# A change to a kernel

A Trainium2 kernel in Tile. Each change is traced through the code before it is run; then its result is given, and at the end why.

## The inputs

From the reference program:

~~~python
D_MODEL = 1024
BATCH = 1
SEQ = 512
DEPTH = 1
DEC_BATCH = 8
DEC_SEQ = 1
PAST_LEN = 4096
PAGE_SIZE = 128
RET_DK = 256
RET_HEADS = D_MODEL // 256
RET_DV = 2 * RET_DK
RET_QK = RET_HEADS * RET_DK
RET_V = RET_HEADS * RET_DV
RET_CHUNK = 128
ROPE_BASE = 10000.0
GM_GROUPS = 4
GM_WIDTH = D_MODEL
GM_CG = GM_WIDTH // GM_GROUPS
GM_CHUNK = 128
D_FF = ((8 * D_MODEL // 3 + 255) // 256) * 256
EPS = 1e-6
D_IN = 2 * RET_QK + 2 * RET_V + 2 * GM_WIDTH + 2 * D_MODEL
SPLIT_IDX = (
    RET_QK,
    2 * RET_QK,
    2 * RET_QK + RET_V,
    2 * RET_QK + 2 * RET_V,
    2 * RET_QK + 2 * RET_V + GM_WIDTH,
    2 * RET_QK + 2 * RET_V + 2 * GM_WIDTH,
    2 * RET_QK + 2 * RET_V + 2 * GM_WIDTH + D_MODEL,
)
kernel_name = "retention_gmlp_hybrid_step"
_drawn_inputs = setup_inputs
def setup_inputs(seed: int = 0) -> dict:
    key = jax.random.key(seed)
    ks = jax.random.split(key, 20)
    nrm = lambda k, shape, s: jax.random.normal(k, shape, jnp.float32) * s
    return {
        "x_prompt": nrm(ks[0], (BATCH, SEQ, D_MODEL), 1.0),
        "x_sample": nrm(ks[1], (DEC_BATCH, DEC_SEQ, D_MODEL), 1.0),
        "state_ret": nrm(ks[2], (DEPTH, DEC_BATCH, RET_HEADS, RET_DK, RET_DV), 0.5),
        "norm_mix_g": 1.0 + nrm(ks[3], (DEPTH, D_MODEL), 0.05),
        "w_in": nrm(ks[4], (DEPTH, D_MODEL, D_IN), D_MODEL ** -0.5),
        "w_ret_o": nrm(ks[5], (DEPTH, RET_V, D_MODEL), RET_V ** -0.5),
        "gm_ln_g": 1.0 + nrm(ks[6], (DEPTH, GM_WIDTH), 0.05),
        "gm_ln_b": nrm(ks[7], (DEPTH, GM_WIDTH), 0.02),
        "gm_ws": nrm(ks[8], (DEPTH, GM_GROUPS, GM_CHUNK, GM_CHUNK), GM_CHUNK ** -0.5),
        "gm_bs": 1.0 + nrm(ks[9], (DEPTH, GM_GROUPS, GM_CHUNK), 0.1),
        "w_gm_o": nrm(ks[10], (DEPTH, GM_WIDTH, D_MODEL), GM_WIDTH ** -0.5),
        "w_o": nrm(ks[11], (DEPTH, D_MODEL, D_MODEL), D_MODEL ** -0.5),
        "norm_ffn_g": 1.0 + nrm(ks[12], (DEPTH, D_MODEL), 0.05),
        "w_ffn_in": nrm(ks[13], (DEPTH, D_MODEL, 2 * D_FF), D_MODEL ** -0.5),
        "w_ffn_down": nrm(ks[14], (DEPTH, D_FF, D_MODEL), D_FF ** -0.5),
        "norm_final_g": 1.0 + nrm(ks[15], (D_MODEL,), 0.05),
    }
def setup_inputs(seed=0):
    import zlib
    import numpy as np
    out = dict(_drawn_inputs(seed))
    spreads = {}
    factors = {'gm_ln_b': 2.874}
    for name, (base, spread) in spreads.items():
        noise = np.random.default_rng([zlib.crc32(name.encode()), seed]).standard_normal(out[name].shape)
        drawn = base * np.exp(spread * noise) if base else spread * noise
        out[name] = __import__('jax').numpy.asarray(drawn.astype(out[name].dtype))
    for name, factor in factors.items():
        out[name] = (out[name] * factor).astype(out[name].dtype)
    return out
~~~

## The kernel

This version passes the check below. Parts that the changes do not touch are left out, as marked.

~~~python
from contextlib import ExitStack
import concourse.bass as bass
import concourse.tile as tile
from concourse import mybir
from concourse._compat import with_exitstack
F32 = mybir.dt.float32
F32R = mybir.dt.float32r
I32 = mybir.dt.int32
AF = mybir.ActivationFunctionType
ALU = mybir.AluOpType
P = 128
D = 1024
KT = D // P
NP = 512
NS = 8
T = NP + NS
HT = T // 2
H = 4
DK = 256
DV = 512
NC = 4
G = 4
FF = 2816
NF = FF // P
PAST = 4096
EPS = 1e-6
SQW = 72
def halves(ap):
    return ap.rearrange("p (a b) -> p a b", a=2)
@with_exitstack
def step_kernel(ctx: ExitStack, tc: tile.TileContext, io):
    nc = tc.nc
# ... lines 33 to 39 stand in the diff
    psa = ctx.enter_context(tc.tile_pool(name="psa", bufs=4, space=bass.MemoryType.PSUM))
    def ttile(name):
        return tmp.tile([P, T], F32, name=name, tag="tmp")
    def pair(name):
# ... lines 44 to 49 stand in the diff
        return psa.tile([P, 512], F32, name=name, tag="aux")
    def ev(ps):
        return ps[:, :, 0:HT]
    def split(hi, lo, src, hi_eng=None, lo_eng=None):
        if hi_eng is None:
            nc.scalar.copy(out=hi, in_=src)
# ... lines 56 to 73 stand in the diff
                )
    def small_rsqrt(v, n, parts=P):
        i0 = small.tile([P, 16], I32, name="rs_i0")[:parts, 0:n]
        y = small.tile([P, 16], I32, name="rs_y")[:parts, 0:n]
        t = small.tile([P, 16], F32, name="rs_t")[:parts, 0:n]
        nc.vector.tensor_scalar(out=i0, in0=v.bitcast(I32), scalar1=1, scalar2=None, op0=ALU.logical_shift_right)
        nc.vector.tensor_scalar(out=y, in0=i0, scalar1=-1.0, scalar2=float(0x5F3759DF), op0=ALU.mult, op1=ALU.add)
        y = y.bitcast(F32)
        for _ in range(3):
            nc.vector.scalar_tensor_tensor(out=t, in0=y, scalar=-0.5, in1=y, op0=ALU.mult, op1=ALU.mult)
# ... lines 84 to 96 stand in the diff
        nc.vector.scalar_tensor_tensor(out=t, in0=y, scalar=-0.5, in1=y, op0=ALU.mult, op1=ALU.mult)
        nc.vector.tensor_tensor(out=t, in0=t, in1=v, op=ALU.mult)
# ... lines 99 to 118 stand in the diff
    def scaled_split(pr, src, g):
        nc.scalar.activation(out=pr[:, 0, :], in_=src, func=AF.Copy, scale=g)
        nc.vector.scalar_tensor_tensor(
            out=pr[:, 1, :], in0=src, scalar=g, in1=pr[:, 0, :].bitcast(F32), op0=ALU.mult, op1=ALU.subtract
        )
    ones_r = const.tile([P, P], F32R, name="ones_r")
    nc.vector.memset(ones_r.bitcast(F32), 1.0)
    ones_f = const.tile([P, P], F32, name="ones_f")
    nc.vector.memset(ones_f, 1.0)
    gains = const.tile([P, 3, KT], F32, name="gains")
# ... lines 129 to 177 stand in the diff
            w = weights(io["w_ret_o"][h, m2], 8)
            for s in range(2):
                ps = acc_psum("ps_ro")
                for j in range(NC):
                    product(ps, w, 4 * s + j, gated[j], j == 0, j == NC - 1)
                if h == 0:
                    if s == 0:
                        br.append(wide(f"br{m2}"))
                    nc.scalar.copy(out=halves(br[m2][:, s, :]), in_=ev(ps))
                else:
                    dst = halves(br[m2][:, s, :])
# ... lines 189 to 269 stand in the diff
            for d in range(2):
                for a, b in ((kh, qh), (kh, ql), (kl, qh)):
                    nc.tensor.matmul(
                        ps[:, 0:n], a[:, d, s * P : (s + 1) * P], b[:, d, s * P : NP], start=i == 0, stop=i == 5
                    )
                    i += 1
# ... lines 276 to 383 stand in the diff
            nc.gpsimd.dma_start(out=t, in_=src.partition_broadcast(P))
            return t
        lng = bload("lng", [P, D], io["lng"])
        lnb = bload("lnb", [P, D], io["lnb"])
        bst = bload("bst", [P, G * P], io["bs"])
        ws00 = bload("ws00", [P, 2 * G], io["ws00"])
        wst = gp.tile([P, G, P], F32, name="wst")
        nc.gpsimd.dma_start(out=wst, in_=io["wsT"])
        nc.gpsimd.affine_select(
            out=wst, in_=wst, compare_op=ALU.is_ge, fill=0.0, base=0, pattern=[[0, G], [1, P]], channel_multiplier=-1
        )
        wsh = gp.tile([P, G, P], F32R, name="wsh")
        wsl = gp.tile([P, G, P], F32R, name="wsl")
        split(wsh, wsl, wst)
        gvt = [flat(wide(f"gvt{c}")) for c in range(NC)]
        gvs = gp.tile([NS, D], F32, name="gvs")
        for j in range(KT):
            pv = z_tile(56 + j, "ps_gv")
            t = ttile("gvf")
            nc.vector.tensor_tensor(out=halves(t), in0=ev(pv), in1=halves(rstd), op=ALU.mult)
            nc.scalar.activation(out=t, in_=t, func=AF.Gelu_apprx_tanh)
            ps = aux("ps_gvt")
            for c in range(NC):
                nc.tensor.transpose(out=ps[:, c * P : (c + 1) * P], in_=t[:, c * P : (c + 1) * P], identity=ident)
            ps2 = aux("ps_gvs")
            nc.tensor.matmul(ps2[0:NS, 0:P], t[:, NP:T], ident, start=True, stop=True)
            for c in range(NC):
# ... lines 411 to 417 stand in the diff
            mv = small.tile([P, 2], F32, name="mv", bufs=2)
            for i in range(2):
                nc.vector.bn_stats(out=st[:parts, i, :], in_=v[:, i * 512 : (i + 1) * 512])
            nc.vector.bn_aggr(out=mv[:parts], in_=st[:parts].rearrange("p a b -> p (a b)"))
            ve = small.tile([P, 1], F32, name="ve", bufs=2)
            nc.vector.tensor_scalar(out=ve[:parts], in0=mv[:parts, 1:2], scalar1=EPS, scalar2=None, op0=ALU.add)
            r = small_rsqrt(ve[:parts], 1, parts)
            nc.vector.tensor_scalar(
                out=v, in0=v, scalar1=mv[:parts, 0:1], scalar2=r, op0=ALU.subtract, op1=ALU.mult
# ... lines 427 to 436 stand in the diff
            for j2 in range(2):
                ps = aux("ps_mix")
                for jj in range(4):
                    j = 4 * j2 + jj
                    fs = slice(j * P, (j + 1) * P)
                    for n, (a, b) in enumerate(((hi, wsh), (hi, wsl), (lo, wsh))):
                        nc.tensor.matmul(
                            ps[:, jj * P : (jj + 1) * P], a[:, fs], b[:, j // 2, :], start=n == 0, stop=n == 2
                        )
                for i in range(2):
                    g = 2 * j2 + i
                    nc.vector.tensor_tensor(
                        out=mixed[g][:, :, c * P : (c + 1) * P],
                        in0=ps[:, i * 256 : (i + 1) * 256].rearrange("p (a t) -> p a t", a=2),
                        in1=bst[:, g * P : (g + 1) * P].unsqueeze(1).to_broadcast([P, 2, P]), op=ALU.add,
                    )
        ps = aux("ps_gst")
        for j in range(KT):
            nc.tensor.matmul(
                ps[:, j * NS : (j + 1) * NS], gvs[:, j * P : (j + 1) * P], ident[0:NS, 0:NS], start=True, stop=True
            )
        for j in range(KT):
            g = j // 2
            nc.vector.tensor_scalar(
                out=mixed[g][:, j % 2, NP:T], in0=ps[:, j * NS : (j + 1) * NS], scalar1=ws00[:, g : g + 1],
                scalar2=ws00[:, G + g : G + g + 1], op0=ALU.mult, op1=ALU.add,
            )
        gm = []
        for j in range(KT):
            pu = z_tile(48 + j, "ps_gu")
            u = ttile("gu")
            nc.vector.tensor_tensor(out=halves(u), in0=ev(pu), in1=halves(rstd), op=ALU.mult)
            nc.scalar.activation(out=u, in_=u, func=AF.Gelu_apprx_tanh)
            nc.gpsimd.tensor_tensor(out=u, in0=u, in1=mixed[j // 2][:, j % 2, :], op=ALU.mult)
            pr = pair(f"gm{j}")
            split(pr[:, 0, :], pr[:, 1, :], u)
            gm.append(pr)
# ... lines 474 to 487 stand in the diff
        ps = acc_psum("ps_gm")
        for kt in range(KT):
            product(ps, w, kt, gm[kt], kt == 0, kt == KT - 1)
        s = ttile("ms")
        nc.vector.tensor_tensor(out=halves(s), in0=ev(ps), in1=halves(sg[i // 2][:, i % 2, :]), op=ALU.mult)
        nc.gpsimd.tensor_tensor(out=s, in0=s, in1=br[i // 2][:, i % 2, :], op=ALU.add)
        pr = pair(f"m{i}")
        split(pr[:, 0, :], pr[:, 1, :], s)
        mm.append(pr)
    hs = []
    hg = []
    sq = const.tile([P, T], F32, name="sq")
    for i in range(KT):
        xt = ttile("xr")
        nc.sync.dma_start(out=xt, in_=io["xT"][i * P : (i + 1) * P, :])
        w = weights(io["w_o"][i], KT)
        ps = acc_psum("ps_wo")
        for kt in range(KT):
            product(ps, w, kt, mm[kt], kt == 0, kt == KT - 1)
        if i % 2 == 0:
            hs.append(wide(f"h{i // 2}"))
        hi = hs[i // 2][:, i % 2, :]
        nc.vector.tensor_tensor(out=halves(hi), in0=ev(ps), in1=halves(xt), op=ALU.add)
        pr = pair(f"hg{i}")
        scaled_split(pr, hi, gains[:, 1, i : i + 1])
        hg.append(pr)
        add_square(sq, hi, i == 0)
    def ffn_tile(m, name):
        w = weights(io["w_ffn_in"][m], KT)
        ps = acc_psum(name)
        for kt in range(KT):
            product(ps, w, kt, hg[kt], kt == 0, kt == KT - 1)
        return ps
    fp = ctx.enter_context(tc.tile_pool(name="fp", bufs=1))
    rstd = const.tile([P, T], F32, name="rstd")
    act = []
# ... lines 524 to 530 stand in the diff
        nc.scalar.activation(out=a, in_=a, func=AF.Silu)
        pu = ffn_tile(NF + i, "ps_fu")
        b = ttile("fb")
        nc.vector.tensor_tensor(out=halves(b), in0=ev(pu), in1=halves(rstd), op=ALU.mult)
        nc.gpsimd.tensor_tensor(out=a, in0=a, in1=b, op=ALU.mult)
# ... lines 536 to 560 stand in the diff
    import concourse.bacc as bacc
    from concourse.bass_utils import run_bass_kernel_spmd
    f = np.float32
    a = {k: np.asarray(v) for k, v in inputs.items()}
    def blocks(w, kt):
        k, m = w.shape
        return np.ascontiguousarray(w.reshape(kt, P, m // P, P).transpose(2, 1, 0, 3)).reshape(m // P, P, kt * P)
    arrays = {
        "xT": np.ascontiguousarray(np.concatenate([a["x_prompt"][0], a["x_sample"][:, 0]], 0).T),
        "st": np.ascontiguousarray(a["state_ret"][0]),
        "w_in": blocks(a["w_in"][0], KT),
        "w_ret_o": np.ascontiguousarray(
            a["w_ret_o"][0].reshape(H, NC, P, 4, 2, P).transpose(0, 3, 2, 4, 1, 5)
        ).reshape(H, 4, P, 8 * P),
        "w_gm_o": blocks(a["w_gm_o"][0], KT),
        "w_o": blocks(a["w_o"][0], KT),
        "w_ffn_in": blocks(a["w_ffn_in"][0], KT),
        "w_ffn_down": blocks(a["w_ffn_down"][0], NF),
        "gains": np.ascontiguousarray(
            np.stack([a["norm_mix_g"][0], a["norm_ffn_g"][0], a["norm_final_g"]]).reshape(3, KT, P).transpose(2, 0, 1)
# ... lines 581 to 587 left out
    inv = (10000.0 ** (-(np.arange(DK // 2) / (DK // 2)))).astype(f)
    pos = np.concatenate([np.arange(NP), np.full(NS, PAST)]).astype(f)
    ang = (pos[None, :] * inv[:, None]).astype(np.float64)
    arrays["cos"] = np.cos(ang).astype(f)
    arrays["sin"] = np.sin(ang).astype(f)
    gam = 1.0 - 2.0 ** (-5.0 - np.arange(H))
    diff = np.arange(NP)[None, :] - np.arange(P)[:, None]
    arrays["dec"] = np.where(diff >= 0, gam[:, None, None] ** np.maximum(diff, 0)[None], 0.0).astype(f) * f(DK**-0.5)
    age = NP - 1 - (np.arange(NC)[None, None, :] * P + np.arange(P)[:, None, None])
    arrays["kdec"] = ((gam[None, :, None] ** age) * DK**-0.5).astype(f).reshape(P, H * NC)
    arrays["ident"] = np.eye(P, dtype=f)
    arrays["sel"] = np.concatenate([np.eye(NS, dtype=f)] * 2)
    outs = {"yT": (D, T), "rsp": (H, DK, DV), "rss": (NS, H, DK, DV), "gmv": (NS, D)}
# ... lines 601 to 607 stand in the diff
    return (
        np.ascontiguousarray(y[:, 0:NP].T)[None],
        np.ascontiguousarray(y[:, NP:T].T)[:, None],
        res["out_rsp"][None, None],
        res["out_rss"][None],
        res["out_gmv"][None, :, None],
    )
~~~

## The check

Each version is built for the chip and then run in the instruction-level simulator with its race detector on. The run must end, and the outputs must be finite and agree with the reference within bounds. A version can fail by a data race, a semaphore race, a deadlock, NaN or inf, wrong values, a read of memory that it has not written, or a refusal by the build. The simulator fills memory that was never written with NaN and refuses most reads of bytes that still belong to an earlier tile. Tile gives a tile its slot at its first write; tiles of one tag take their slots in the order in which the code first writes them, while other ready work may be reordered; a deadlock over slots is found when the kernel is built.

## Change 1, to the kernel above

~~~diff
--- before.py
+++ after.py
@@ -33,7 +33,7 @@
     const = ctx.enter_context(tc.tile_pool(name="const", bufs=1))
     wp = ctx.enter_context(tc.tile_pool(name="wp", bufs=2))
     big = ctx.enter_context(tc.tile_pool(name="big", bufs=NBIG))
-    tmp = ctx.enter_context(tc.tile_pool(name="tmp", bufs=7))
+    tmp = ctx.enter_context(tc.tile_pool(name="tmp", bufs=NTMP))
     small = ctx.enter_context(tc.tile_pool(name="small", bufs=3))
     dram = ctx.enter_context(tc.tile_pool(name="dram", bufs=1, space=bass.MemoryType.DRAM))
     psm = ctx.enter_context(tc.tile_pool(name="psm", bufs=2, space=bass.MemoryType.PSUM))
@@ -44,6 +44,8 @@
         return big.tile([P, 2, T], F32R, name=name, tag="big")
     def wide(name, dt=F32):
         return big.tile([P, 2, T], dt, name=name, tag="big")
+    def flat(t):
+        return t.rearrange("p a b -> p (a b)")[:, 0:D]
     def acc_psum(name):
         return psm.tile([P, 2, 512], F32, name=name, tag="mm")
     def aux(name):
@@ -56,18 +58,24 @@
         else:
             hi_eng.tensor_copy(out=hi, in_=src)
         (lo_eng or nc.vector).tensor_tensor(out=lo, in0=src, in1=hi.bitcast(F32), op=ALU.subtract)
-    def weights(src, n):
+    def weights(src, n, cuts=(), keep=False):
         raw = wp.tile([P, 8 * P], F32, name="wraw", tag="wraw", bufs=3)
-        nc.sync.dma_start(out=raw[:, 0 : n * P], in_=src)
-        hi = wp.tile([P, 8 * P], F32R, name="whi", tag="whi")
-        lo = wp.tile([P, 8 * P], F32R, name="wlo", tag="wlo")
-        split(hi[:, 0 : n * P], lo[:, 0 : n * P], raw[:, 0 : n * P])
+        if keep:
+            hi, lo = flat(wide("khi", F32R)), flat(wide("klo", F32R))
+        else:
+            hi = wp.tile([P, 8 * P], F32R, name="whi", tag="whi")
+            lo = wp.tile([P, 8 * P], F32R, name="wlo", tag="wlo")
+        at = [0, *cuts, n]
+        for a, b in zip(at, at[1:]):
+            sl = slice(a * P, b * P)
+            nc.sync.dma_start(out=raw[:, sl], in_=src[:, sl])
+            split(hi[:, sl], lo[:, sl], raw[:, sl])
         return hi, lo
-    def product(ps, w, at, x, first, last):
+    def product(ps, w, at, x, first, last, fs=(0, 1)):
         sl = slice(at * P, (at + 1) * P)
         wh, wl = w[0][:, sl], w[1][:, sl]
         for n, (a, k) in enumerate(((wh, 0), (wh, 1), (wl, 0))):
-            for f in range(2):
+            for f in fs:
                 nc.tensor.matmul(
                     ps[:, f, 0:HT], a, x[:, k, f * HT : (f + 1) * HT],
                     start=first and n == 0, stop=last and n == 2,
@@ -84,13 +92,23 @@
             nc.vector.tensor_tensor(out=t, in0=t, in1=v, op=ALU.mult)
             nc.vector.scalar_tensor_tensor(out=y, in0=t, scalar=1.5, in1=y, op0=ALU.add, op1=ALU.mult)
         return y
-    def row_rstd(out, ps):
-        y = ttile("rr_y")
-        v = ttile("rr_v")
-        t = ttile("rr_t")
+    def stile(name, dt=F32):
+        return tmp.tile([P, T], dt, name=name, tag="stat", bufs=4)
+    def rsqrt_table():
+        one = small.tile([P, 1], F32, name="one", bufs=1)
+        nc.scalar.activation(out=one, in_=ones_f[:, 0:1], func=AF.Abs_reciprocal_sqrt)
+    def newton_rstd(out, ps, scale, n):
+        y, v, t = (stile(f"rr_{x}")[:, 0:n] for x in "yvt")
+        nc.vector.tensor_scalar(out=v, in0=ps, scalar1=scale, scalar2=EPS, op0=ALU.mult, op1=ALU.add)
+        nc.scalar.activation(out=y, in_=v, func=AF.Abs_reciprocal_sqrt)
+        nc.vector.scalar_tensor_tensor(out=t, in0=y, scalar=-0.5, in1=y, op0=ALU.mult, op1=ALU.mult)
+        nc.vector.tensor_tensor(out=t, in0=t, in1=v, op=ALU.mult)
+        nc.vector.scalar_tensor_tensor(out=out, in0=t, scalar=1.5, in1=y, op0=ALU.add, op1=ALU.mult)
+    def row_rstd(out, ps, width):
+        y, v, t = (stile(f"rr_{x}") for x in "yvt")
         for f in range(2):
             nc.vector.tensor_scalar(
-                out=v[:, f * HT : (f + 1) * HT], in0=ps[f][:, 0:HT], scalar1=1.0 / D, scalar2=EPS,
+                out=v[:, f * HT : (f + 1) * HT], in0=ps[f][:, 0:HT], scalar1=1.0 / width, scalar2=EPS,
                 op0=ALU.mult, op1=ALU.add,
             )
         nc.scalar.activation(out=y, in_=v, func=AF.Abs_reciprocal_sqrt)
@@ -99,20 +117,20 @@
         nc.vector.scalar_tensor_tensor(out=out, in0=t, scalar=1.5, in1=y, op0=ALU.add, op1=ALU.mult)
     def add_square(acc, src, first):
         if first:
-            nc.gpsimd.tensor_tensor(out=acc, in0=src, in1=src, op=ALU.mult)
+            nc.scalar.activation(out=acc, in_=src, func=AF.Square)
         else:
-            q = ttile("sq")
-            nc.gpsimd.tensor_tensor(out=q, in0=src, in1=src, op=ALU.mult)
+            q = stile("sqr")
+            nc.scalar.activation(out=q, in_=src, func=AF.Square)
             nc.gpsimd.tensor_tensor(out=acc, in0=acc, in1=q, op=ALU.add)
     def row_sums(acc):
-        pr = pair("sqp")
-        split(pr[:, 0, :], pr[:, 1, :], acc)
+        pr = [stile(f"sq{x}", F32R) for x in "hl"]
+        split(pr[0], pr[1], acc)
         out = []
         for f in range(2):
             ps = aux("ps_ss")
             for k in range(2):
                 nc.tensor.matmul(
-                    ps[:, 0:HT], ones_r, pr[:, k, f * HT : (f + 1) * HT], start=k == 0, stop=k == 1
+                    ps[:, 0:HT], ones_r, pr[k][:, f * HT : (f + 1) * HT], start=k == 0, stop=k == 1
                 )
             out.append(ps)
         return out
@@ -129,49 +147,68 @@
     nc.gpsimd.dma_start(out=gains, in_=io["gains"])
     def load(name, shape, src):
         t = const.tile(shape, F32, name=name)
-        nc.gpsimd.dma_start(out=t, in_=src)
+        nc.sync.dma_start(out=t, in_=src)
         return t
     rstd = const.tile([P, T], F32, name="rstd")
     sq = const.tile([P, T], F32, name="sq")
     xg = []
-    for kt in range(KT):
-        xt = ttile("xt")
+    xs = []
+    xw = []
+    def x_tile(kt):
+        if kt % 2 == 0:
+            xw.append(wide("xw"))
+        xt = xw[-1][:, kt % 2, :]
         nc.sync.dma_start(out=xt, in_=io["xT"][kt * P : (kt + 1) * P, :])
         pr = pair(f"xg{kt}")
         scaled_split(pr, xt, gains[:, 0, kt : kt + 1])
         xg.append(pr)
-        add_square(sq, xt, kt == 0)
-    cos_r = load("cos_r", [P, T], io["cos"])
-    sin_r = load("sin_r", [P, T], io["sin"])
-    ident = load("ident", [P, P], io["ident"])
-    sel = load("sel", [2 * NS, NS], io["sel"])
-    kdec = load("kdec", [P, NC * H], io["kdec"])
-    def z_tile(m, name):
-        w = weights(io["w_in"][m], KT)
+        xs.append(xt)
+    def z_tile(m, name, w=None):
+        w = w or weights(io["w_in"][m], KT)
         ps = acc_psum(name)
         for kt in range(KT):
             product(ps, w, kt, xg[kt], kt == 0, kt == KT - 1)
         return ps
+    rsqrt_table()
+    x_tile(0)
+    w_first = [weights(io["w_in"][0], KT, (2, 4))]
+    x_tile(1)
+    x_tile(2)
+    w_first.append(weights(io["w_in"][1], KT, (4,)))
+    for kt in range(3, KT):
+        x_tile(kt)
+    for kt in range(KT):
+        add_square(sq, xs[kt], kt == 0)
+    cos_r = load("cos_r", [P, T], io["cos"])
+    sin_r = load("sin_r", [P, T], io["sin"])
+    ident = load("ident", [P, P], io["ident"])
+    kdec = load("kdec", [P, NC * H], io["kdec"])
+    sel = load("sel", [2 * NS, NS], io["sel"])
     def first_stats():
-        row_rstd(rstd, row_sums(sq))
+        row_rstd(rstd, row_sums(sq), D)
         nc.vector.tensor_tensor(out=cos_r, in0=cos_r, in1=rstd, op=ALU.mult)
         nc.vector.tensor_tensor(out=sin_r, in0=sin_r, in1=rstd, op=ALU.mult)
-    scratch = [dram.tile([NC, NS, P], F32, name=f"vscr{h}") for h in range(H)]
+    scratch = [dram.tile([NS, NC, P], F32, name=f"vscr{h}") for h in range(H)]
     br = []
-    def rotated(base, name, stats=False):
-        p1 = z_tile(base, f"{name}1")
-        if stats:
-            first_stats()
-        p2 = z_tile(base + 1, f"{name}2")
+    def rotated(base, name, first=False):
+        def turns(i, src):
+            c, s = (tmp.tile([P, T], F32, name=f"r{x}", tag="rope", bufs=4) for x in "cs")
+            nc.vector.tensor_tensor(out=halves(c), in0=src, in1=halves(cos_r), op=ALU.mult)
+            nc.vector.tensor_tensor(out=halves(s), in0=src, in1=halves(sin_r), op=ALU.mult)
+            return c, s
+        if first:
+            raw = wide("raw")
+            for i in range(2):
+                ps = z_tile(base + i, f"{name}{i}", w_first and w_first.pop(0))
+                nc.scalar.copy(out=halves(raw[:, i, :]), in_=ev(ps))
+            if name == "q":
+                first_stats()
+            (a, c), (b, d) = (turns(i, halves(raw[:, i, :])) for i in range(2))
+        else:
+            (a, c), (b, d) = (turns(i, ev(z_tile(base + i, f"{name}{i}"))) for i in range(2))
         out = wide(f"{name}f")
-        a, b = ttile("ra"), ttile("rb")
-        nc.vector.tensor_tensor(out=halves(a), in0=ev(p1), in1=halves(cos_r), op=ALU.mult)
-        nc.vector.tensor_tensor(out=halves(b), in0=ev(p2), in1=halves(sin_r), op=ALU.mult)
-        nc.gpsimd.tensor_tensor(out=out[:, 0, :], in0=a, in1=b, op=ALU.subtract)
-        a, b = ttile("rc"), ttile("rd")
-        nc.vector.tensor_tensor(out=halves(a), in0=ev(p1), in1=halves(sin_r), op=ALU.mult)
-        nc.vector.tensor_tensor(out=halves(b), in0=ev(p2), in1=halves(cos_r), op=ALU.mult)
-        nc.gpsimd.tensor_tensor(out=out[:, 1, :], in0=a, in1=b, op=ALU.add)
+        nc.gpsimd.tensor_tensor(out=out[:, 0, :], in0=a, in1=d, op=ALU.subtract)
+        nc.gpsimd.tensor_tensor(out=out[:, 1, :], in0=c, in1=b, op=ALU.add)
         return out
     def gate_out(h, gated):
         for m2 in range(KT // 2):
@@ -189,81 +226,49 @@
                     nc.vector.tensor_tensor(out=dst, in0=ev(ps), in1=dst, op=ALU.add)
     def head(h, prev, dec, qst):
         gamma = 1.0 - 2.0 ** (-5 - h)
-        dtab = const.tile([P, NP], F32, name="dtab", bufs=2)
-        nc.gpsimd.dma_start(out=dtab, in_=io["dec"][h])
-        qf = rotated(2 * h, "q", stats=h == 0)
+        qf = rotated(2 * h, "q", first=h == 0)
         qh, ql = wide("qh", F32R), wide("ql", F32R)
         split(qh[:, :, 0:NP], ql[:, :, 0:NP], qf[:, :, 0:NP])
-        for d in range(2):
-            for b in range(NS):
-                c = qst[:, d, b, b : b + NS + 1 : NS]
-                nc.vector.tensor_copy(out=c[:, 0:1], in_=qf[:, d, NP + b : NP + b + 1])
-                nc.vector.tensor_tensor(
-                    out=c[:, 1:2], in0=qf[:, d, NP + b : NP + b + 1], in1=c[:, 0:1].bitcast(F32), op=ALU.subtract
-                )
+        qs_hi, qs_lo = (
+            qst[:, :, i : i + (NS - 1) * (SQW + 1) + 1 : SQW + 1] for i in (0, NS)
+        )
+        nc.vector.tensor_copy(out=qs_hi, in_=qf[:, :, NP:T])
+        nc.vector.tensor_tensor(out=qs_lo, in0=qf[:, :, NP:T], in1=qs_hi.bitcast(F32), op=ALU.subtract)
         if prev is not None:
-            gate_out(h - 1, prev)
-        kf = rotated(8 + 2 * h, "k")
+            prev.stats()
+        kf = rotated(8 + 2 * h, "k", first=h == 0)
         kh, kl = wide("kh", F32R), wide("kl", F32R)
         split(kh[:, :, 0:NP], kl[:, :, 0:NP], kf[:, :, 0:NP])
         ks = small.tile([P, 2, NS], F32, name="ks", bufs=2)
-        nc.vector.tensor_scalar(
-            out=ks, in0=kf[:, :, NP:T], scalar1=DK**-0.5, scalar2=None, op0=ALU.mult
-        )
+        nc.vector.tensor_scalar(out=ks, in0=kf[:, :, NP:T], scalar1=DK**-0.5, scalar2=None, op0=ALU.mult)
+        dtab = const.tile([P, NP], F32, name="dtab")
+        nc.sync.dma_start(out=dtab, in_=io["dec"][h])
         kth, ktl = wide("kth", F32R), wide("ktl", F32R)
-        for c2 in range(2):
-            ps = aux("ps_kt")
-            for cc in range(2):
-                c = 2 * c2 + cc
-                for d in range(2):
-                    nc.tensor.transpose(
-                        out=ps[:, cc * DK + d * P : cc * DK + (d + 1) * P],
-                        in_=kf[:, d, c * P : (c + 1) * P], identity=ident,
+        def keys_by_token():
+            for c2 in range(2):
+                ps = aux("ps_kt")
+                for cc in range(2):
+                    c = 2 * c2 + cc
+                    for d in range(2):
+                        nc.tensor.transpose(
+                            out=ps[:, cc * DK + d * P : cc * DK + (d + 1) * P],
+                            in_=kf[:, d, c * P : (c + 1) * P], identity=ident,
+                        )
+                for cc in range(2):
+                    c = 2 * c2 + cc
+                    src = ps[:, cc * DK : (cc + 1) * DK]
+                    dst = slice(cc * DK, (cc + 1) * DK)
+                    g = kdec[:, h * NC + c : h * NC + c + 1]
+                    nc.scalar.activation(out=kth[:, c2, dst], in_=src, func=AF.Copy, scale=g)
+                    nc.vector.scalar_tensor_tensor(
+                        out=ktl[:, c2, dst], in0=src, scalar=g, in1=kth[:, c2, dst].bitcast(F32),
+                        op0=ALU.mult, op1=ALU.subtract,
                     )
-            for cc in range(2):
-                c = 2 * c2 + cc
-                src = ps[:, cc * DK : (cc + 1) * DK]
-                dst = slice(cc * DK, (cc + 1) * DK)
-                g = kdec[:, h * NC + c : h * NC + c + 1]
-                nc.scalar.activation(out=kth[:, c2, dst], in_=src, func=AF.Copy, scale=g)
-                nc.vector.scalar_tensor_tensor(
-                    out=ktl[:, c2, dst], in0=src, scalar=g, in1=kth[:, c2, dst].bitcast(F32),
-                    op0=ALU.mult, op1=ALU.subtract,
-                )
-        vt = [wide(f"vt{i}", F32R) for i in range(4)]
-        vs = small.tile([P, NC, NS], F32, name="vs", bufs=2)
-        for j in range(NC):
-            pv = z_tile(16 + 4 * h + j, "ps_v")
-            vf = ttile("vf")
-            nc.vector.tensor_tensor(out=halves(vf), in0=ev(pv), in1=halves(rstd), op=ALU.mult)
-            nc.vector.tensor_copy(out=vs[:, j, :], in_=vf[:, NP:T])
-            ps = aux("ps_vt")
-            for c in range(NC):
-                nc.tensor.transpose(out=ps[:, c * P : (c + 1) * P], in_=vf[:, c * P : (c + 1) * P], identity=ident)
-            for c2 in range(2):
-                src = ps[:, c2 * 256 : (c2 + 1) * 256].rearrange("p (a b) -> p a b", a=2)
-                hi = vt[2 * c2][:, :, j * P : (j + 1) * P]
-                lo = vt[2 * c2 + 1][:, :, j * P : (j + 1) * P]
-                split(hi, lo, src)
-        def vtile(c, k):
-            return vt[2 * (c // 2) + k][:, c % 2, 0:DV]
-        ps = aux("ps_vs")
-        nc.tensor.matmul(ps[0 : NC * NS, 0:P], vs.rearrange("p j b -> p (j b)"), ident, start=True, stop=True)
-        vrow = small.tile([NC * NS, P], F32, name="vrow", bufs=2)
-        nc.scalar.copy(out=vrow, in_=ps[0 : NC * NS, 0:P])
-        nc.gpsimd.dma_start(out=scratch[h].rearrange("j b c -> (j b) c"), in_=vrow)
         sch = wide("sch", F32R), wide("sch2", F32R)
         scl = wide("scl", F32R), wide("scl2", F32R)
         def score(s, k):
-            t = (sch, scl)[k]
-            if s == 0:
-                return t[0][:, 0, 0:512]
-            if s == 1:
-                return t[0][:, 1, 0:384]
-            if s == 2:
-                return t[1][:, 0, 0:256]
-            return t[1][:, 1, 0:128]
-        for s in range(NC):
+            return (sch, scl)[k][s // 2][:, s % 2, 0 : NP - s * P]
+        def scores(s):
             n = NP - s * P
             ps = aux("ps_sc")
             i = 0
@@ -276,108 +281,160 @@
             st = ttile("sct")
             nc.vector.tensor_tensor(out=st[:, 0:n], in0=ps[:, 0:n], in1=dtab[:, 0:n], op=ALU.mult)
             split(score(s, 0), score(s, 1), st[:, 0:n])
+        vt = [wide(f"vt{i}", F32R) for i in range(4)]
+        vs = small.tile([P, NC, NS], F32, name="vs", bufs=2)
+        def vtile(c, k):
+            return vt[2 * (c // 2) + k][:, c % 2, 0:DV]
+        def value(j):
+            pv = z_tile(16 + 4 * h + j, "ps_v")
+            vf = ttile("vf")
+            nc.vector.tensor_tensor(out=halves(vf), in0=ev(pv), in1=halves(rstd), op=ALU.mult)
+            nc.vector.tensor_copy(out=vs[:, j, :], in_=vf[:, NP:T])
+            return vf
+        def value_by_token(j, vf):
+            ps = aux("ps_vt")
+            for c in range(NC):
+                nc.tensor.transpose(out=ps[:, c * P : (c + 1) * P], in_=vf[:, c * P : (c + 1) * P], identity=ident)
+            for c2 in range(2):
+                src = ps[:, c2 * 256 : (c2 + 1) * 256].rearrange("p (a b) -> p a b", a=2)
+                hi = vt[2 * c2][:, :, j * P : (j + 1) * P]
+                lo = vt[2 * c2 + 1][:, :, j * P : (j + 1) * P]
+                split(hi, lo, src)
+        if prev is not None:
+            gated = prev.gated()
+        v0 = value(0)
+        v1 = value(1)
+        if prev is not None:
+            gate_out(h - 1, gated)
+        keys_by_token()
+        value_by_token(0, v0)
+        scores(0)
+        scores(1)
+        v2 = value(2)
+        value_by_token(1, v1)
+        scores(2)
+        scores(3)
+        v3 = value(3)
+        value_by_token(2, v2)
+        ps = aux("ps_vs")
+        nc.tensor.matmul(ps[0 : NC * NS, 0:P], vs.rearrange("p j b -> p (j b)"), ident, start=True, stop=True)
+        vrow = small.tile([NC * NS, P], F32, name="vrow", bufs=2)
+        nc.scalar.copy(out=vrow, in_=ps[0 : NC * NS, 0:P])
+        nc.gpsimd.dma_start(out=scratch[h].rearrange("b j c -> j b c"), in_=vrow)
+        gts = []
+        def gate(j):
+            pg = z_tile(32 + 4 * h + j, "ps_g")
+            if j % 2 == 0:
+                gts.append(wide("gt"))
+            g = gts[-1][:, j % 2, :]
+            nc.vector.tensor_tensor(out=halves(g), in0=ev(pg), in1=halves(rstd), op=ALU.mult)
+            nc.scalar.activation(out=g, in_=g, func=AF.Silu)
+            return g
+        def sample(b, pso):
+            S = dec.tile([P, 2, DV], F32, name="S", bufs=3)
+            nc.sync.dma_start(out=S, in_=io["st"][b, h].rearrange("(a p) v -> p a v", p=P))
+            vb = dec.tile([P, DV], F32, name="vb", bufs=2)
+            nc.gpsimd.dma_start(out=vb, in_=scratch[h][b].rearrange("j c -> (j c)").partition_broadcast(P))
+            for d in range(2):
+                kv = dec.tile([P, DV], F32, name="kv", bufs=2)
+                nc.scalar.activation(out=kv, in_=vb, func=AF.Copy, scale=ks[:, d, b : b + 1])
+                nc.vector.scalar_tensor_tensor(
+                    out=S[:, d, :], in0=S[:, d, :], scalar=gamma, in1=kv, op0=ALU.mult, op1=ALU.add
+                )
+                sh = dec.tile([P, DV], F32R, name="sh", bufs=2)
+                sl = dec.tile([P, DV], F32R, name="sl", bufs=2)
+                split(sh, sl, S[:, d, :], lo_eng=(nc.vector, nc.gpsimd)[d])
+                for x, part in enumerate((sh, sl)):
+                    nc.tensor.matmul(
+                        pso[0:SQW, :], qst[:, d, b * SQW : (b + 1) * SQW], part,
+                        start=b == 0 and d == 0 and x == 0, stop=b == NS - 1 and d == 1 and x == 1,
+                    )
+            nc.gpsimd.dma_start(out=io["rss"][b, h].rearrange("(a p) v -> p a v", p=P), in_=S)
         of = [wide("of0"), wide("of1")]
-        ss = small.tile([P, NC], F32, name="ss", bufs=2)
-        for c in range(NC):
+        def output(j):
             ps = aux("ps_o")
             i = 0
-            for s in range(c + 1):
+            for s in range(NC):
                 for k, l in ((0, 0), (0, 1), (1, 0)):
                     nc.tensor.matmul(
-                        ps, score(s, k)[:, (c - s) * P : (c - s + 1) * P], vtile(s, l),
-                        start=i == 0, stop=i == 3 * c + 2,
+                        ps[:, s * P : NP], vtile(s, l)[:, j * P : (j + 1) * P], score(s, k),
+                        start=i == 0, stop=i == 11,
                     )
                     i += 1
-            dst = of[c // 2][:, c % 2, 0:DV]
-            nc.vector.tensor_copy(out=dst, in_=ps)
-            junk = ttile("junk")
-            nc.scalar.activation(out=junk[:, 0:DV], in_=dst, func=AF.Square, accum_out=ss[:, c : c + 1])
-        nc.vector.tensor_scalar(out=ss, in0=ss, scalar1=1.0 / DV, scalar2=EPS, op0=ALU.mult, op1=ALU.add)
-        rs = small_rsqrt(ss, NC)
-        for c in range(NC):
-            dst = of[c // 2][:, c % 2, 0:DV]
-            nc.vector.tensor_scalar(out=dst, in0=dst, scalar1=rs[:, c : c + 1], scalar2=None, op0=ALU.mult)
-        sf = wide("sf")
-        for d in range(2):
-            ps = aux("ps_s")
-            i = 0
-            for c in range(NC):
-                ksl = slice((c % 2) * DK + d * P, (c % 2) * DK + (d + 1) * P)
-                for a, l in ((kth, 0), (kth, 1), (ktl, 0)):
-                    nc.tensor.matmul(ps, a[:, c // 2, ksl], vtile(c, l), start=i == 0, stop=i == 11)
-                    i += 1
-            nc.scalar.copy(out=sf[:, d, 0:DV], in_=ps)
-        nc.gpsimd.dma_start(out=io["rsp"][h].rearrange("(a p) v -> p a v", p=P), in_=sf[:, :, 0:DV])
+            nc.scalar.copy(out=of[j // 2][:, j % 2, 0:NP], in_=ps)
+        def last_state():
+            sf = wide("sf")
+            for d in range(2):
+                ps = aux("ps_s")
+                i = 0
+                for c in range(NC):
+                    ksl = slice((c % 2) * DK + d * P, (c % 2) * DK + (d + 1) * P)
+                    for a, l in ((kth, 0), (kth, 1), (ktl, 0)):
+                        nc.tensor.matmul(ps, a[:, c // 2, ksl], vtile(c, l), start=i == 0, stop=i == 11)
+                        i += 1
+                nc.scalar.copy(out=sf[:, d, 0:DV], in_=ps)
+            nc.gpsimd.dma_start(out=io["rsp"][h].rearrange("(a p) v -> p a v", p=P), in_=sf[:, :, 0:DV])
+        gt = [gate(0)]
+        value_by_token(3, v3)
         pso = aux("pso")
-        for b in range(NS):
-            S = dec.tile([P, 2, DV], F32, name="S", bufs=3)
-            nc.gpsimd.dma_start(out=S, in_=io["st"][b, h].rearrange("(a p) v -> p a v", p=P))
-            vb = dec.tile([P, NC, P], F32, name="vb", bufs=2)
-            nc.gpsimd.dma_start(out=vb, in_=scratch[h][:, b, :].partition_broadcast(P))
-            kv = dec.tile([P, 2, DV], F32, name="kv", bufs=1)
-            for d in range(2):
-                nc.scalar.activation(
-                    out=kv[:, d, :], in_=vb.rearrange("p j c -> p (j c)"), func=AF.Copy, scale=ks[:, d, b : b + 1]
-                )
-            nc.vector.scalar_tensor_tensor(out=S, in0=S, scalar=gamma, in1=kv, op0=ALU.mult, op1=ALU.add)
-            nc.gpsimd.dma_start(out=io["rss"][b, h].rearrange("(a p) v -> p a v", p=P), in_=S)
-            sh = dec.tile([P, 2, DV], F32R, name="sh", bufs=1)
-            sl = dec.tile([P, 2, DV], F32R, name="sl", bufs=1)
-            split(sh, sl, S)
-            for d in range(2):
-                for x, part in enumerate((sh, sl)):
-                    nc.tensor.matmul(
-                        pso[0:SQW, :], qst[:, d, b, :], part[:, d, :],
-                        start=b == 0 and d == 0 and x == 0, stop=b == NS - 1 and d == 1 and x == 1,
-                    )
-        orow = small.tile([2 * NS, DV], F32, name="orow", bufs=1)
+        for b in range(2):
+            sample(b, pso)
+        output(0)
+        output(1)
+        gt.append(gate(1))
+        for b in range(2, 4):
+            sample(b, pso)
+        output(2)
+        output(3)
+        gt.append(gate(2))
+        for b in range(4, 6):
+            sample(b, pso)
+        gt.append(gate(3))
+        rsqrt_table()
+        for b in range(6, 8):
+            sample(b, pso)
+        last_state()
+        orow = ttile("orow")[0 : 2 * NS, 0:DV]
         nc.scalar.copy(out=orow, in_=pso[0 : 2 * NS, :])
         ps = aux("ps_ot")
         for j in range(NC):
             nc.tensor.matmul(ps[:, j * NS : (j + 1) * NS], orow[:, j * P : (j + 1) * P], sel, start=True, stop=True)
-        os_ = small.tile([P, NC, NS], F32, name="os_", bufs=2)
-        osq = small.tile([P, NC, NS], F32, name="osq", bufs=2)
-        nc.vector.tensor_copy(out=os_.rearrange("p j b -> p (j b)"), in_=ps[:, 0 : NC * NS])
-        nc.vector.tensor_tensor(out=osq, in0=os_, in1=os_, op=ALU.mult)
-        ps = aux("ps_oq")
-        nc.tensor.matmul(ps[:, 0 : NC * NS], ones_f, osq.rearrange("p j b -> p (j b)"), start=True, stop=True)
-        so = small.tile([P, NS], F32, name="so", bufs=2)
-        nc.vector.tensor_reduce(
-            out=so, in_=ps[:, 0 : NC * NS].rearrange("p (j b) -> p b j", j=NC), axis=mybir.AxisListType.X, op=ALU.add
-        )
-        nc.vector.tensor_scalar(out=so, in0=so, scalar1=1.0 / DV, scalar2=EPS, op0=ALU.mult, op1=ALU.add)
-        ro = small_rsqrt(so, NS)
-        for j in range(NC):
-            nc.vector.tensor_tensor(out=os_[:, j, :], in0=os_[:, j, :], in1=ro, op=ALU.mult)
-        gated = []
-        for j in range(NC):
-            pg = z_tile(32 + 4 * h + j, "ps_g")
-            gt = ttile("gt")
-            nc.vector.tensor_tensor(out=halves(gt), in0=ev(pg), in1=halves(rstd), op=ALU.mult)
-            nc.scalar.activation(out=gt, in_=gt, func=AF.Silu)
-            ps = aux("ps_oT")
-            for c in range(NC):
-                nc.tensor.transpose(
-                    out=ps[:, c * P : (c + 1) * P], in_=of[c // 2][:, c % 2, j * P : (j + 1) * P], identity=ident
-                )
-            nc.vector.tensor_tensor(out=gt[:, 0:NP], in0=gt[:, 0:NP], in1=ps, op=ALU.mult)
-            nc.vector.tensor_tensor(out=gt[:, NP:T], in0=gt[:, NP:T], in1=os_[:, j, :], op=ALU.mult)
-            pr = pair(f"gated{j}")
-            split(pr[:, 0, :], pr[:, 1, :], gt)
-            gated.append(pr)
-        return gated
-    gated = None
+        for i in range(2):
+            nc.vector.tensor_copy(
+                out=of[i][:, :, NP:T], in_=ps[:, 2 * i * NS : 2 * (i + 1) * NS].rearrange("p (j b) -> p j b", j=2)
+            )
+        class Gating:
+            def stats(self):
+                s, q = stile("oss"), stile("osq")
+                nc.scalar.activation(out=s, in_=of[0][:, 0, :], func=AF.Square)
+                for j in range(1, NC):
+                    if j > 1:
+                        q = stile("osq")
+                    nc.scalar.activation(out=q, in_=of[j // 2][:, j % 2, :], func=AF.Square)
+                    nc.vector.tensor_tensor(out=s, in0=s, in1=q, op=ALU.add)
+                self.ro = stile("ro")
+                row_rstd(self.ro, row_sums(s), DV)
+                for j in range(NC):
+                    nc.gpsimd.tensor_tensor(out=gt[j], in0=gt[j], in1=of[j // 2][:, j % 2, :], op=ALU.mult)
+            def gated(self):
+                out = []
+                for j in range(NC):
+                    nc.vector.tensor_tensor(out=gt[j], in0=gt[j], in1=self.ro, op=ALU.mult)
+                    pr = pair(f"gated{j}")
+                    split(pr[:, 0, :], pr[:, 1, :], gt[j])
+                    out.append(pr)
+                return out
+        return Gating()
+    gating = None
     with tc.tile_pool(name="dec", bufs=1) as dec:
-        qst = dec.tile([P, 2, NS, SQW], F32R, name="qst")
+        qst = dec.tile([P, 2, NS * SQW], F32R, name="qst")
         nc.vector.memset(qst.bitcast(F32), 0.0)
         for h in range(H):
-            gated = head(h, gated, dec, qst)
+            gating = head(h, gating, dec, qst)
     def sig_gate(m, name, out):
         pa = z_tile(m, name)
         nc.vector.tensor_tensor(out=halves(out), in0=ev(pa), in1=halves(rstd), op=ALU.mult)
         nc.scalar.activation(out=out, in_=out, func=AF.Sigmoid)
-    def flat(t):
-        return t.rearrange("p a b -> p (a b)")[:, 0:D]
     def gmlp(gp):
         def bload(name, shape, src):
             t = gp.tile(shape, F32, name=name)
@@ -411,7 +468,11 @@
                 eng = nc.scalar.copy if c % 2 else nc.vector.tensor_copy
                 eng(out=gvt[c][:, j * P : (j + 1) * P], in_=ps[:, c * P : (c + 1) * P])
             nc.scalar.copy(out=gvs[:, j * P : (j + 1) * P], in_=ps2[0:NS, 0:P])
-            if j == 1:
+            if j == 0:
+                gating.stats()
+            if j == 2:
+                gated = gating.gated()
+            if j == 4:
                 gate_out(H - 1, gated)
         def layer_norm(v, parts):
             st = small.tile([P, 2, 6], F32, name="bst6", bufs=2)
@@ -427,10 +488,17 @@
             )
             nc.gpsimd.tensor_tensor(out=v, in0=v, in1=lng[:parts], op=ALU.mult)
             nc.gpsimd.tensor_tensor(out=v, in0=v, in1=lnb[:parts], op=ALU.add)
+        def ret_gate(i):
+            s = ttile("sa")
+            sig_gate(64 + i, "ps_ar", s)
+            dst = br[i // 2][:, i % 2, :]
+            nc.gpsimd.tensor_tensor(out=dst, in0=dst, in1=s, op=ALU.mult)
         mixed = [wide(f"mix{i}") for i in range(KT // 2)]
         layer_norm(gvs, NS)
         nc.gpsimd.dma_start(out=io["gmv"], in_=gvs)
         for c in range(NC):
+            ret_gate(2 * c)
+            ret_gate(2 * c + 1)
             layer_norm(gvt[c], P)
             hi, lo = flat(wide("gvh", F32R)), flat(wide("gvl", F32R))
             split(hi, lo, gvt[c])
@@ -474,14 +542,10 @@
         return gm
     with tc.tile_pool(name="gp", bufs=1) as gp:
         gm = gmlp(gp)
-    for i in range(KT):
-        s = ttile("sa")
-        sig_gate(64 + i, "ps_ar", s)
-        dst = br[i // 2][:, i % 2, :]
-        nc.gpsimd.tensor_tensor(out=dst, in0=dst, in1=s, op=ALU.mult)
     sg = [wide(f"sg{i}") for i in range(KT // 2)]
     for i in range(KT):
         sig_gate(72 + i, "ps_ag", sg[i // 2][:, i % 2, :])
+    rsqrt_table()
     mm = []
     for i in range(KT):
         w = weights(io["w_gm_o"][i], KT)
@@ -524,7 +588,7 @@
     for i in range(NF):
         pg = ffn_tile(i, "ps_fg")
         if i == 0:
-            row_rstd(rstd, row_sums(sq))
+            row_rstd(rstd, row_sums(sq), D)
             sq = const.tile([P, T], F32, name="sq")
         a = ttile("fa")
         nc.vector.tensor_tensor(out=halves(a), in0=ev(pg), in1=halves(rstd), op=ALU.mult)
@@ -536,25 +600,56 @@
         pr = fp.tile([P, 2, T], F32R, name=f"act{i}") if i < NFP else pair(f"act{i}")
         split(pr[:, 0, :], pr[:, 1, :], a)
         act.append(pr)
-    for i in range(KT):
-        ps = acc_psum("ps_fd")
+    def down(i, ps):
+        ws = []
         for k0 in range(0, NF, 8):
             n = min(8, NF - k0)
-            w = weights(io["w_ffn_down"][i][:, k0 * P : (k0 + n) * P], n)
-            for k in range(n):
-                product(ps, w, k, act[k0 + k], k0 + k == 0, k0 + k == NF - 1)
+            w = weights(io["w_ffn_down"][i][:, k0 * P : (k0 + n) * P], n, keep=i == KT - 1)
+            ws += [(w, k) for k in range(n)]
+            if i < KT - 1:
+                for k in range(k0, k0 + n):
+                    product(ps, *ws[k], act[k], k == 0, k == NF - 1)
+        if i == KT - 1:
+            for f in range(2):
+                for k in range(NF):
+                    product(ps, *ws[k], act[k], k == 0, k == NF - 1, (f,))
+    rsqrt_table()
+    hn = []
+    for i in range(KT - 1):
+        ps = acc_psum("ps_fd")
+        down(i, ps)
         hi = hs[i // 2][:, i % 2, :]
         nc.vector.tensor_tensor(out=halves(hi), in0=ev(ps), in1=halves(hi), op=ALU.add)
         add_square(sq, hi, i == 0)
-    rstd = const.tile([P, T], F32, name="rstd")
-    row_rstd(rstd, row_sums(sq))
-    for i in range(KT):
-        y = ttile("y")
+        nc.scalar.activation(out=hi, in_=hi, func=AF.Copy, scale=gains[:, 2, i : i + 1])
+        hn.append(hi)
+    i = KT - 1
+    hi = hs[i // 2][:, i % 2, :]
+    ps = acc_psum("ps_fd")
+    down(i, ps)
+    for f in range(2):
+        cols = slice(f * HT, (f + 1) * HT)
+        nc.vector.tensor_tensor(out=hi[:, cols], in0=ps[:, f, 0:HT], in1=hi[:, cols], op=ALU.add)
+        q = ttile("sq")[:, 0:HT]
+        nc.scalar.activation(out=q, in_=hi[:, cols], func=AF.Square)
+        st = aux("ps_ss")
+        nc.tensor.matmul(st[:, 0:HT], ones_f, sq[:, cols], start=True, stop=False)
+        nc.tensor.matmul(st[:, 0:HT], ones_f, q, start=False, stop=True)
+        r = ttile("r3")[:, 0:HT]
+        newton_rstd(r, st[:, 0:HT], 1.0 / D, HT)
         nc.vector.scalar_tensor_tensor(
-            out=y, in0=hs[i // 2][:, i % 2, :], scalar=gains[:, 2, i : i + 1], in1=rstd, op0=ALU.mult, op1=ALU.mult
+            out=hi[:, cols], in0=hi[:, cols], scalar=gains[:, 2, i : i + 1], in1=r, op0=ALU.mult, op1=ALU.mult
         )
-        nc.sync.dma_start(out=io["yT"][i * P : (i + 1) * P, :], in_=y)
+        for k in range(KT - 1):
+            y = hn[k][:, cols]
+            eng = nc.gpsimd if k % 3 == 2 else nc.vector
+            eng.tensor_tensor(out=y, in0=y, in1=r, op=ALU.mult)
+        for k in range(KT // 2):
+            nc.sync.dma_start(
+                out=io["yT"].rearrange("(k a p) t -> k p a t", p=P, a=2)[k][:, :, cols], in_=hs[k][:, :, cols]
+            )
 NBIG = 26
+NTMP = 5
 NFP = 8
 def kernel(**inputs):
     import numpy as np
@@ -601,7 +696,7 @@
     nc = bacc.Bacc("TRN2", target_bir_lowering=False, num_devices=1)
     io = {k: nc.dram_tensor(f"in_{k}", v.shape, F32, kind="ExternalInput").ap() for k, v in arrays.items()}
     io |= {k: nc.dram_tensor(f"out_{k}", s, F32, kind="ExternalOutput").ap() for k, s in outs.items()}
-    with tile.TileContext(nc) as tc:
+    with tile.TileContext(nc, schedule_with_timeline_sim=True) as tc:
         step_kernel(tc, io)
     res = run_bass_kernel_spmd(nc, [{f"in_{k}": v for k, v in arrays.items()}], core_ids=[0]).results[0]
     y = res["out_yT"]
~~~

### Trace

1. Hunks in order.
- `tmp` tag "tmp" drops from 7 slots to `NTMP = 5`.
- `flat` moves up.
- `weights` gains `cuts` and `keep` ("big" slots); `product` gains `fs`.
- New tag "stat" (4 slots), `rsqrt_table`, `newton_rstd`, a `width` argument.
- Squares move to ScalarE; `row_sums` uses "stat".
- Loads move to sync; x staged in "big"; two weight blocks preloaded; `scratch` becomes [8,4,128]; new tag "rope" (4 slots).
- `head`: `qst` flattened, `dtab` to one slot, work reordered, transposed `scratch` write.
- `output` becomes feature-major; `sample` splits per d; `Gating` defers the norm.
- `gmlp`: stats at j=0, gated at j=2, `gate_out` at j=4.
- `ret_gate` moves into `gmlp`; its old loop goes.
- Two `row_rstd` width and table-load edits.
- `down` keeps weights for i=7; the last norm runs per half.
- `schedule_with_timeline_sim=True`.

2. Preload. `w_first` holds both "whi" and both "wlo" slots until the two q tiles run. Their inputs are xg0..7 and need 8+4 "big" slots, which are free. For k, `w_first and w_first.pop(0)` yields `[]`, and `w or weights(...)` loads. Cuts [0,2,4,8] cover all 1024 columns.

3. Rotation. `turns(0)` gives a=p1·cos, c=p1·sin; `turns(1)` gives b=p2·cos, d=p2·sin. Then `a - d` and `c + b` match the old formulas. Four "rope" tiles fill four slots and are freed by the two GpSimd ops. `first_stats()` scales `cos_r` before the first `turns`, once only (`name == "q"` with `first`).

4. `qst`. With `SQW + 1` = 73, hi lands at 0, 73, …, 511, that is column b of block b·72. Lo lands at 8, 81, …, 519, column b+8, below 576. The rest is the memset zero. `pso` rows b and b+8 are summed by `sel` as before.

5. Can "stat" deadlock in `stats`? First writes run s, q, q, q, sqh, sql, v, y, t, ro. Each q dies at its add. The split holds s, sqh, sql: 3. v starts beside sqh, sql: 3. At ro's write y and t are read and v is dead, so at most 4. `ro` lives until `gated()`, and between them only "rope", "big" and "tmp" tiles are written. No cycle forms.

6. Does "big" exceed 26? Middle head h=2: xg 8, br 4, previous gt 2 and of 2 make 16. qf, qh, ql make 19, then 18. `stats` frees of: 16. kf, kh, kl: 19. Four gated pairs replace two gt: at most 22, then 21. `gate_out` frees them: 17. kth, ktl come and kf dies: 18. vt adds 4: 22. `scores(0)` adds 2 and `scores(2)` adds 2: exactly 26. `scores(3)` needs no new "big" slot and frees qh, ql, kh, kl: 22. gt, of0, of1 reach 25; `output(3)` frees four score tiles; gt and sf reach 23. At h=1 br is allocated while gated is live: 21. In `gmlp` the peak with gvt and gated is 22. In `down(7)`: hs 4, act 14, kept 6 make 24, hg being dead. The count touches the limit and does not pass it.

7. "tmp" at 5. v0 and v1 span `gate_out`, whose printed lines take no `ttile`. Afterwards at most two values and one `sct` are live. The final halves hold q and r. Five suffice.

8. `output(j)`. Matmul i=0 has `start` and writes `ps[:, 0:512]`; s=1..3 add on columns 128:512, 256:512, 384:512 with score widths 384, 256, 128. The Trainium skill, "PSUM — Partial Sum Buffer", says a matmul without the first flag adds where the bit is set, and s=0 set all 512 columns. `pso` keeps one of four "aux" banks as its own tile, so no other `start` clears its bits; three banks rotate.

9. Norm. `of[i][:, :, NP:T]` is written from `ps_ot` columns 16i..16i+16, and `0:NP` by `output`, so all 520 columns exist before `Square` reads them. The sum over j and partitions, divided by `DV`, is the old statistic. The product gt·of·ro equals the old gating.

10. `scratch`. `vrow` rows are (j b); the destination `"b j c -> j b c"` walks j, b, c in the same order, 4096 elements, each named once. The read `scratch[h][b]` is 512 contiguous values in (j c) order. Write and read go through one pool tile, which Tile orders. Whether the builder accepts [4,8,128] against [32,128] is not in the printed lines.

11. Operand legality. The GpSimd ops touch a, b, c, d, gt, of, S, sh, sl, hn, r, among others: all SBUF. Each new VectorE op has at most one PSUM input. A GpSimd write of F32R (`lo_eng` at d=1) is new; the Trainium skill does not say whether it is restricted.

12. Single slots on sync. `dtab` for head h waits on `scores(3)` of head h−1, and the fourth S waits on the first `rss` store; both come earlier in the code and depend on nothing later in the sync queue.

13. `ret_gate(2c)` reads br, finished at j=4 of the earlier loop, and the first `rstd`, replaced only after `w_o`. The order add-then-gate holds.

14. Last norm. `sq` holds tiles 0..6, each squared before its gain is applied in place; q adds tile 7 in the same accumulation group. Halves f=0 and f=1 use separate banks, each with `start` at k=0, n=0. Row k·256+a·128+p matches `hs[k][:, a]`, i=2k+a.

15. SBUF bytes per partition, 32-byte padding: big 26·4160 = 108160; tmp, stat, rope 13·2080 = 27040; wp 7·4096 = 28672; const 512·3+96+4·2080+64+32+2048 = 12096; small 576+32+128+256+1024+128+64+64 = 2272. Sum 178240. dec is 4608+12288+4·4096 = 33280; fp is 8·4160 = 33280; gp is 20512. Peak 211520. The Trainium skill, "SBUF — State Buffer", gives about 208 KiB usable, leaving about 1,300 bytes. Tiles in omitted lines are not counted.

16. Weighing. No fault is certain on the printed lines. The possible ones are all build refusals: the margin of about 1,300 bytes first, then the unequal DMA shapes, the GpSimd F32R write and the new context keyword. A slot deadlock ranks lower, since step 6 peaks at exactly 26. The riskiest new access is the partial-width accumulation in `output`, closed by `start=i == 0` on the full-width s=0 matmul. The version is expected to pass.

Verdict before the run: it passes the check (chance of passing: 62 in 100).

### Result

The version passed the check.

## Why change 1 passed

A near version deadlocked:

~~~text
DeadlockException: Deadlock detected!
Tile khi_13655 (needed by I-13658, InstTensorCopy from kernel.py::57) is waiting for a slot of tag 'big' of pool 'big' (bufs=26); all of that tag's slots are held by act10_10427, act11_10546, act12_10665, act13_10784, act14_10903, act15_11022, act16_11141, act17_11260, act18_11379, act19_11498, act20_11617, act21_11736, act8_10189, act9_10308, h0_8640, h1_8767, h2_8896, h3_9025, khi_13631, khi_13637, khi_13643, khi_13649, klo_13632, klo_13638, klo_13644, klo_13650.
[cut]
~~~

From that version to this one:

~~~diff
--- before.py
+++ after.py
@@ -605,5 +605,6 @@
         for k0 in range(0, NF, 8):
             n = min(8, NF - k0)
-            ws += [(weights(io["w_ffn_down"][i][:, k0 * P : (k0 + n) * P], n, keep=i == KT - 1), k) for k in range(n)]
+            w = weights(io["w_ffn_down"][i][:, k0 * P : (k0 + n) * P], n, keep=i == KT - 1)
+            ws += [(w, k) for k in range(n)]
             if i < KT - 1:
                 for k in range(k0, k0 + n):
~~~

The place that the near version tests is the kept weights in `down` at `i == KT - 1`. With `keep`, each call of `weights` takes two "big" slots (`khi`, `klo`). Both stay live until the `f = 1` pass reads them, and that pass comes after the `f = 0` pass over all 22 values of k. The rule comes from the code: every kept tile must hold a slot at the same time, beside h0..h3 (4) and act8..act21 (14), within `NBIG = 26`. That leaves 8 slots.

The line `w = weights(...)` before `ws += [(w, k) for k in range(n)]` makes one call per `k0` (0, 8, 16): 6 slots, 24 in all.

The near version put `weights(...)` inside the comprehension, one call per k: 22 calls, 44 slots. Its message lists the 14 act tiles, the 4 h tiles, four `khi` and four `klo`, 26 in all, with the fifth, khi_13655, waiting. None of these holders can be released before the `f = 0` pass finishes, and that pass needs the waiting tile. For `i < KT - 1`, `keep` is false and each product follows its load, so `whi` and `wlo` rotate. A deadlock over slots is found at build and gives no program.

The trace in hindsight. Step 6 decided it: "hs 4, act 14, kept 6 make 24" matches the 18 other holders in the near version's message. Step 16 named `output` as the riskiest access; the near run points to these slots.

Step 5 is false in "only "rope", "big" and "tmp" tiles are written": `wraw`, `whi`, `wlo`, `ks`, `dtab` and PSUM tiles are written there too. None is a "stat" tile, so its conclusion stands. Step 6 is one too high in "the peak with gvt and gated is 22": xg 8, br 4, gvt 4 and gt 2 make 18, and the first `gt` tile is freed before `gated2` is written, so the peak is 21.

Steps 10, 11 and 15 rested on unprinted builder behaviour and an approximate SBUF limit. The pass shows that the build accepts the `scratch` shapes, the GpSimd F32R write, the SBUF total (211520 bytes by the trace's count, which leaves out omitted lines) and the new keyword; behaviour on a chip was not run.

To carry over. When a change keeps loaded tiles for a second pass, count how often the allocating call really runs (once per block or once per element of a comprehension). Add those tiles to the tag's other live tiles and compare the sum with `bufs`.
